# A change to a kernel

A Trainium2 kernel in raw Bass. Each change is traced through the code before it is run; then its result is given, and at the end why.

## The inputs

From the reference program:

~~~python
D_MODEL = 1024
BATCH = 1
SEQ = 256
DEPTH = 2
N_MIXERS = 2
SB_HEADS = 16
SB_HEAD_DIM = D_MODEL // SB_HEADS
Q_BLOCK = 128
D_RNN = (D_MODEL * 5) // 4
LRU_BLOCKS = 10
LRU_BLOCK_W = D_RNN // LRU_BLOCKS
CONV_W = 4
LRU_C = 8.0
D_FF = ((8 * D_MODEL // 3 + 127) // 128) * 128
N_SUB = 3
MACARON_W = 0.5
EPS = 1e-6
N_SB_LAYERS = (DEPTH + 1) // 2
N_LRU_LAYERS = DEPTH // 2
DEPTH_2 = 4
CHUNK = 64
N_MIXERS_2 = 3
MLA_HEADS = 16
QK_NOPE = 64
QK_ROPE = 32
V_HEAD = 64
Q_LORA = 384
KV_LORA = 256
ROPE_THETA = 10000.0
CONV_WIDTH = 31
POOL_WINDOWS = (2, 4, 8, 16)
POOL_GROUPS = len(POOL_WINDOWS)
D_FF_2 = 4 * D_MODEL
NORM_EPS = 1e-6
NEG_INF = -1e30
_first_inputs = second_inputs
_narrow_inputs = second_inputs
_drawn_inputs = setup_inputs
def setup_inputs(seed=0):
    out = dict(first_inputs(seed))
    for name, value in second_inputs(seed + 1).items():
        if name != "x":
            out[name + "_2"] = value
    return out
def setup_inputs(seed=0):
    import zlib
    import numpy as np
    out = dict(_drawn_inputs(seed))
    spreads = {}
    factors = {'lru_b_r': 4.537}
    for name, (base, spread) in spreads.items():
        noise = np.random.default_rng([zlib.crc32(name.encode()), seed]).standard_normal(out[name].shape)
        drawn = base * np.exp(spread * noise) if base else spread * noise
        out[name] = __import__('jax').numpy.asarray(drawn.astype(out[name].dtype))
    for name, factor in factors.items():
        out[name] = (out[name] * factor).astype(out[name].dtype)
    return out
~~~

## The kernel

This version passes the check below. Parts that the changes do not touch are left out, as marked.

~~~python
from contextlib import ExitStack
import numpy as np
import concourse.bass as bass
from concourse import mybir
F32 = mybir.dt.float32
F32R = mybir.dt.float32r
I32 = mybir.dt.int32
ALU = mybir.AluOpType
ACT = mybir.ActivationFunctionType
AX_X = mybir.AxisListType.X
P = 128
D = 1024
S = 256
# ... lines 14 to 16 left out
DR = 1280
NB = DR // P
# ... lines 19 to 46 left out
class Counts:
    def __init__(self):
        self.n = {}
    def get(self, what):
        return self.n.get(what, 0)
    def add(self, what, by):
        self.n[what] = self.get(what) + by
    def next(self, what):
        self.add(what, 1)
        return self.get(what) - 1
# ... lines 57 to 65 left out
def build(nc, t, out, stop=None):
    ctx = ExitStack()
    def sb(name, shape, dt=F32):
        return ctx.enter_context(nc.sbuf_tensor(name, shape, dt))
    def sem(name):
        return ctx.enter_context(nc.semaphore(name))
    with ctx:
# ... lines 73 to 87 left out
        ident = sb("ident", [P, P])
# ... lines 89 to 91 left out
        lsp = sb("lsp", [P, 6, NB])
# ... lines 93 to 142 left out
        def z_banks(m):
            return bk[:, 2 * (m % 3):2 * (m % 3) + 2, 0:384]
# ... lines 145 to 147 left out
        v = place([("lw", [P, 2 * NB, P], F32), ("lg", [P, NB, S], F32), ("lxb", [P, NB, XP], F32),
                   ("lxc", [P, NB, S], F32), ("lri", [P, NB, 2, S], F32)])
        lg, lxb, lxc, lw, lri = (v[n] for n in ("lg", "lxb", "lxc", "lw", "lri"))
        v = place([("more_hi", [P, NB - KD, S], F32R), ("more_lo", [P, NB - KD, S], F32R)])
# ... lines 152 to 160 left out
        v = place([("cu", [P, KD, UP], F32), ("cacc", [P, KD, S], F32), ("stack", [P, KD, 4, XS], F32),
                   ("quads", [P, 2, FOURS, 4, Q], F32), ("wrows", [P, 2, P], F32), ("wcols", [P, FOURS * Q], F32)])
        cu, cacc, stack, quads, wrows, wcols = (
            v[n] for n in ("cu", "cacc", "stack", "quads", "wrows", "wcols"))
# ... lines 165 to 187 left out
        bk = ctx.enter_context(nc.psum_tensor("bk", [P, 8, 512], F32))
# ... lines 189 to 197 left out
        turn_done = sem("turn_done")
        turn_read = sem("turn_read")
# ... lines 200 to 245 left out
        v_ready = sem("v_ready")
# ... lines 247 to 306 left out
        for n, kind in enumerate(kinds):
            groups = list(range(grp, min(grp + GROUPS.get(kind, 0), len(kinds))))
            late = stages[-1]["groups"][-1] if n and stages[-1]["groups"] else None
            stages.append(dict(kind=kind, n=n, c=c, w=w, hid=hid, groups=groups, late=late, nth=kinds[:n].count(kind)))
            c, w, hid, grp = c + CHUNKS[kind], w + WJOBS[kind], hid + PAIRS.get(kind, 0), grp + len(groups)
# ... lines 312 to 343 left out
                return [(lambda o: o[:, 0:2 * QL], lambda r: r[:, h * 2 * QL:(h + 1) * 2 * QL])]
            if c < 2:
                n, wide, at, cw = 2, KVL + ROPE, h * 2 * (KVL + ROPE), KVL + 2 * ROPE
                e = KVL
            else:
                n, wide, at, cw = (2 - h) * 4, NOPE + ROPE, h * 8 * (NOPE + ROPE), P
                e = NOPE
            o3 = lambda o: o[:, 0:n * cw].rearrange("p (a b) -> p a b", b=cw)
            r3 = lambda r: r[:, at:at + n * wide].rearrange("p (a b) -> p a b", b=wide)
            f = ROPE // 2
            return [(lambda o: o3(o)[:, :, 0:wide], lambda r: r3(r)),
                    (lambda o: o3(o)[:, :, wide:wide + f], lambda r: r3(r)[:, :, e + f:e + ROPE]),
                    (lambda o: o3(o)[:, :, wide + f:wide + ROPE], lambda r: r3(r)[:, :, e:e + f])]
        def sq_pair(q):
            return (sig, ev)[q // 2][:, q % 2, :, :]
        def sq_of(j):
            return sq_pair(j // 2)[:, j % 2, :]
        def mod_out(w):
            return bk[:, 4 * (w % 2) + 1, S:S + MODC // P]
        MEAN_CONV = 2 * sum(z["kind"] == "mla" for z in stages[:8]) + 1
        X_END = 4 * len(kinds) + 4
        def lru_t(n):
            return tmp[:, n, :] if n < KD else sig[:, 0, n - KD, :]
        def mod_of(g):
            return (t["mod_w"][g // 3], g % 3 * MODC) if g < 6 else (t["ada_w_2"][(g - 6) // 2], (g - 6) % 2 * MODC)
        def mod_bias(g):
            return col("mod_b", 24 * g, 24) if g < 6 else col("ada_b_2", 24 * (g - 6), 24)
        def is_free(eng, w, i=0):
            eng.wait_ge(bank_free[w % 2], w // 2 + 1 + i)
        def is_read(eng, w, i=0):
            eng.wait_ge(bank_free[w % 2], w // 2 + 2 + i)
        def is_done(eng, c, i=0):
            eng.wait_ge(piece_used, OPS + 2 * c + 8 * i)
        def job_banks(w, n=4, width=S):
            return bk[:, 4 * (w % 2):4 * (w % 2) + n, 0:width]
        def turned_x(w, j):
# ... lines 380 to 385 stand in the diff
            return bk[:, 4 * (w % 2):4 * (w % 2) + 4, :].rearrange("p b n -> p (b n)")[:, 0:n]
        block = ctx.enter_context(nc.Block())
        @block.sync
        def _(sp):
            def chunk(c, src, view, i=0):
                sp.wait_ge(lo_ready, 2 * c + 2 + 8 * i)
                sp.dma_start(view(raw[:, c % RAWS, :]), src).then_inc(landed[c % RAWS], 16)
            def plain(c, w, kt, n, col0, i=0):
                chunk(c, w[kt * P:(kt + n) * P, :][:, bass.ds(col0, 512)].rearrange("(k p) m -> p k m", p=P),
                      lambda r: r[:, 0:n * 512].rearrange("p (k m) -> p k m", m=512), i)
            def some(c, w, kt, n, col0, wide):
                chunk(c, w[kt * P:(kt + n) * P, col0:col0 + wide].rearrange("(k p) m -> p k m", p=P),
                      lambda r: r[:, 0:n * wide].rearrange("p (k m) -> p k m", m=wide))
            def narrow(c, w, col0, i=0):
                chunk(c, w[:, bass.ds(col0, 256)].rearrange("(k p) m -> p k m", p=P),
                      lambda r: r.rearrange("p (k m) -> p k m", m=256), i)
            for name, count in vec[:2]:
                sp.dma_start(rows[ROW[name]:ROW[name] + count, 0, :], vectors[name][:, :]).then_inc(c_loaded, 16)
            for u in range(UNITS):
                if u >= FIRSTS:
                    sp.wait_ge(mod_used, 2 + u - FIRSTS + 1)
                w, at = mod_of(0)
                sp.dma_start(first_mod[:, u % FIRSTS, :], w[u // 2 * P:u // 2 * P + P, at + u % 2 * MODW:at + (u % 2 + 1) * MODW])\
                    .then_inc(first_landed[u % FIRSTS], 16)
            for st in stages:
                c = st["c"]
                if st["kind"] == "ffn1":
                    wg, wd = t["ffn_w_gu"][st["n"] // 3, st["n"] % 3 // 2], t["ffn_w_down"][st["n"] // 3, st["n"] % 3 // 2]
                    with sp.Fori(0, 5) as i:
                        for b in range(4):
                            narrow(c + b, wg, (2 * i + b // 2) * 256 + b % 2 * F1, i)
                    for b in range(2):
                        narrow(c + 20 + b, wg, 10 * 256 + b * F1)
                    for m in range(2):
                        for k in range(6):
                            plain(c + 22 + 6 * m + k, wd, 4 * k, min(4, 22 - 4 * k), 512 * m)
                elif st["kind"] == "sb":
# ... lines 423 to 427 left out
                elif st["kind"] == "lru":
                    for b in range(10):
# ... lines 430 to 439 left out
                        if b == 1:
                            is_done(sp, c)
                            for g, name in enumerate(("lru_w_r", "lru_w_i")):
                                sp.dma_start(lw[:, g * NB:(g + 1) * NB, :], t[name][0].rearrange("n k j -> k n j"))\
# ... lines 444 to 483 left out
        def _(pool):
# ... lines 485 to 526 left out
            pool.memset(ident[:, :], 0.0).then_inc(pool_step, 1)
            pool.wait_ge(pool_step, 1)
            pool.affine_select(out=ident[:, :], in_=ident[:, :], compare_op=ALU.not_equal, fill=1.0, base=0,
# ... lines 530 to 558 left out
            for st in stages:
# ... lines 560 to 590 left out
                elif st["kind"] == "conv":
# ... lines 592 to 595 left out
                    pool.memset(wrows[:, :, :], 0.0).then_inc(wrows_zero, 1)
                    pool.wait_ge(wrows_zero, 2)
                    taps = t["conv_w_dw_2"][0]
                    for f in range(FOURS):
                        n = min(4, WIDTH - 4 * f)
                        pool.dma_start(wrows[Q * (f % 4):Q * (f % 4) + Q, f // 4, 0:Q * n].rearrange("p (i c) -> p i c", c=Q),
# ... lines 602 to 649 left out
                elif st["kind"] == "lru":
                    pool.memset(lxb[:, :, 0:TAPS - 1], 0.0).then_inc(xb_zero, 1)
                    for n in range(NB):
# ... lines 653 to 655 left out
                    for n in range(NB):
# ... lines 657 to 662 left out
        def _(act):
# ... lines 664 to 687 left out
            def partly(i, o, bias=None):
                act.wait_ge(ss_ready, k.get("ss"))
                act.wait_ge(pre_ready, k.get("pre"))
# ... lines 691 to 693 left out
            def tokens_inverse(i, o, bias=None):
                act.wait_ge(ss_ready, k.get("ss"))
                act.wait_ge(pre_ready, k.get("pre"))
# ... lines 697 to 730 left out
            def root(w, scale=1.0):
                inverse_root(job_flat(w, S), scale)
# ... lines 733 to 754 left out
            def y_square(g, w, i):
# ... lines 756 to 760 left out
                if i >= 2:
                    act.wait_ge(ss_ready, k.get("ss"))
# ... lines 763 to 769 left out
            def y_tail(g, w, c):
                act.preload_act_table_set("natural_log_exp_and_others")
                act.wait_ge(t_ready, 4 * g + 2)
                act.wait_ge(ss_ready, k.get("ss"))
# ... lines 774 to 782 left out
            def heads_out(n, bank=4):
                if n >= 0 and n % 2 == 0 and n // 2 < HEADS // 2:
                    act.wait_ge(o_done, k.next("o") + 1)
                    act.activation(a_hi[:, n // 2, :], bk[:, bank + n // 2 % 2, 0:S], ACT.Copy).then_inc(ohi_ready, 1)
            act.dma_start(x[:, :, :], t["x"][0].rearrange("(b p) d -> p b d", p=P)).then_inc(x_landed, 16)
            act.wait_ge(consts, 1)
            act.wait_ge(turn_read, 1)
# ... lines 790 to 796 left out
            act.wait_ge(turn_read, 2)
            act.activation(lsp[:, 0, :], col("lru_lambda", 0, NB), ACT.Abs).then_inc(cact_ready, 1)
# ... lines 799 to 803 left out
            for st in stages:
# ... lines 805 to 815 left out
                if st["kind"] == "ffn2":
                    def relu(w, c, i, e):
                        is_done(act, c + 1 + e, i)
                        act.activation(sig[:, e, :, :], job_banks(w)[:, 2 * e:2 * e + 2, :], ACT.Relu).then_inc(sig_ready, 1)
# ... lines 820 to 835 left out
                elif st["kind"] == "mla":
# ... lines 837 to 842 left out
                    act.activation(sq_pair(0), job_banks(w, 2), ACT.Square).then_inc(sq_ready, 2)
                    pieces(p + 6, p + 8)
                    inverse_root(job_banks(w)[:, 3, :], D / KVL)
# ... lines 846 to 850 left out
                    act.activation(sq_pair(1), job_banks(w + 1, 2), ACT.Square).then_inc(sq_ready, 2)
                    act.activation(sq_pair(2)[:, 0, :], job_banks(w + 1)[:, 2, :], ACT.Square).then_inc(sq_ready, 1)
                    act.activation(cn[:, 0:3, :], job_banks(w + 1, 3), ACT.Copy).then_inc(cq_out, 1)
# ... lines 854 to 856 left out
                    inverse_root(job_banks(w + 1)[:, 3, :], D / QL)
                    for b in range(2):
                        kv_job = w + 2 + 2 * b
                        act.wait_ge(kv_done, 4 * nth + 2 * b + 1)
                        for e in range(2):
                            ins = act.activation(kf[0:NOPE, 8 * b + e:8 * b + 8:2, :],
                                                 job_banks(kv_job)[NOPE * e:NOPE * e + NOPE], ACT.Copy)
# ... lines 864 to 867 left out
                        act.activation(mvt[:, :, 512 * b:512 * b + 512], job_banks(kv_job + 1, 2, 512), ACT.Copy)\
# ... lines 869 to 873 left out
                    for b in range(4):
# ... lines 875 to 877 left out
                        act.activation(qf[0:NOPE, 4 * b:4 * b + 4, :], job_banks(w + 6 + b)[0:NOPE], ACT.Copy)\
# ... lines 879 to 882 left out
                    o0 = k.get("o")
                    m0, zb, ob = HEADS // 2 * nth, 4 * (w % 2), 4 - 4 * (w % 2)
                    for m in range(HEADS // 2 + 4):
                        if m < HEADS // 2:
# ... lines 887 to 889 left out
                            for n in (2 * m, 2 * m + 1):
                                for a in range(2):
                                    s = slice(P * a, P + 2 * P * a)
                                    ins = act.activation(two(mp, m)[:, n % 2, s], bk[:, zb + 2 * (m % 2) + n % 2, s], ACT.Exp,
# ... lines 894 to 898 left out
                        if 2 <= m < HEADS // 2 + 2:
# ... lines 900 to 903 left out
                            act.activation(mpt[:, 2 * (h % 2):2 * (h % 2) + 2, :], bk[:, ob:ob + 2, 0:384], ACT.Copy)\
# ... lines 905 to 910 left out
                elif st["kind"] == "conv":
                    for b in range(4):
                        pieces(p + 4 + 4 * b, p + 8 + 4 * b)
                        is_done(act, c + 1 + 2 * b)
                        for e in range(2):
                            ins = act.activation(sig[:, b % 2, e, :], job_banks(w + b)[:, e, :], ACT.Sigmoid,
# ... lines 917 to 945 left out
                elif st["kind"] == "ffn1":
                    n = st["hid"]
                    def gated(w, slot, pair, i=0):
                        act.activation(sig[:, slot, :, :], job_banks(w, 2), ACT.Silu).then_inc(sig_ready, 1)
# ... lines 950 to 965 left out
                elif st["kind"] == "sb":
                    for b in range(4):
                        pieces(p + 4 + 4 * b, p + 8 + 4 * b)
                        is_done(act, c + 2 + 2 * b)
                        act.activation(qk[:, 4 * b:4 * b + 4, :], job_banks(w + b), ACT.Copy,
                                       scale=DH ** -0.5 if b < 2 else 1.0).then_inc(bank_free[(w + b) % 2], 1)
                        if b == 2:
                            act.wait_ge(later_made, 1)
                            act.activation(ident_r[:, :], ident[:, :], ACT.Copy)
                            act.activation(sb_mr[:, :], sb_m[:, :], ACT.Copy).then_inc(mask_ready, 1)
                    for b in range(2):
                        pieces(p + 20 + 4 * b, p + 24 + 4 * b)
                        is_done(act, c + 10 + 2 * b)
                        act.activation(vt[:, :, 512 * b:512 * b + 512], job_banks(w + 4 + b, 2, 512), ACT.Copy)\
# ... lines 980 to 1001 left out
                elif st["kind"] == "lru":
                    for b in range(5):
                        pieces(p + 4 + 4 * b, p + 8 + 4 * b)
                        is_done(act, c + 2 + 2 * b)
                        banks = job_banks(w + b)
# ... lines 1007 to 1021 left out
                    for n in range(NB):
                        act.wait_ge(ri_done, n + 1)
                        ri = bk[:, (4 * ((w + 3) % 2) + n) % 8, :]
# ... lines 1025 to 1027 left out
                    for n in range(NB):
# ... lines 1029 to 1032 left out
                    for n in range(NB):
                        act.wait_ge(v_ready, n + 1)
# ... lines 1035 to 1040 left out
        def _(pe):
# ... lines 1042 to 1054 left out
            def by_feature(w, act_from=None):
                def go(wh, wl, xh, xl, first, last):
                    if first and act_from is not None:
                        first_feature([(job_banks(w)[:, m, :], wh[:, P * m:P * m + P], wl[:, P * m:P * m + P])
                                       for m in range(4)], act_from)
                        return None
                    for m in range(4):
                        o = job_banks(w)[:, m, :]
# ... lines 1063 to 1068 left out
            def by_token(w):
                def go(wh, wl, xh, xl, first, last):
                    for b in range(2):
                        o = job_banks(w, 2, 512)[:, b, :]
# ... lines 1073 to 1078 left out
            def job(c, w, i, xs, kt0, kts, ready, outs=None, tail=None):
                is_free(pe, w, i)
# ... lines 1081 to 1099 left out
            def keep_busy(bank, n):
                for _ in range(n):
                    pe.matmul(bank[:, 0:P], one1[:, :], one1[:, :], start=True, stop=True)
            def turn_x(w):
                n = 5 * k.next("passages")
                for b in range(2):
                    for j in range(KD):
# ... lines 1107 to 1110 left out
                        ins = pe.transpose(turned_x(w, j)[:, P * b:P * b + P], xt[:, b, P * j:P * j + P], ident[:, :])
# ... lines 1112 to 1121 left out
            def first_gate_up(c, w, act_from, early):
                if not early:
                    gate_up(c, w, 0, act_from=act_from)
                    return
                is_free(pe, w)
                for q in range(2):
                    p = 2 * c + q
                    pe.wait_ge(lo_ready, 2 * RAWS + p + 3)
                    for r in range(4):
                        f = 4 * q + r
                        if f == 0:
                            first_feature([(job_banks(w)[:, m, :], *(z[:, (p + m // 2 * 2) % OPS, P * (m % 2):P * (m % 2) + P]
# ... lines 1134 to 1136 left out
                        for m in range(4):
                            o, s = job_banks(w)[:, m, :], 256 * r + P * (m % 2)
# ... lines 1139 to 1143 left out
            def gate_up(c, w, i, second=None, act_from=None):
                is_free(pe, w, i)
                for q in range(4):
                    p = 2 * c + q
                    pe.wait_ge(lo_ready, 2 * RAWS + p + 1 + 8 * i)
                    for r in range(4):
                        f = q % 2 * 4 + r
                        if act_from is not None and q == 0 and f == 0:
                            first_feature([(job_banks(w)[:, m, :], *(z[:, p % OPS, P * m:P * m + P] for z in (w_hi, w_lo)))
                                           for m in range(2)], act_from)
                            continue
                        if act_from is not None and q < 2:
                            pe.wait_ge(act_ready, act_from + f + 1)
                        for m in range(2):
                            o = job_banks(w)[:, q // 2 * 2 + m, :]
                            wh, wl = (z[:, p % OPS, 256 * r + P * m:256 * r + P * m + P] for z in (w_hi, w_lo))
                            pe.matmul(o, wh, a_hi[:, f, :], start=(f == 0), stop=False)
                            pe.matmul(o, wh, a_lo[:, f, :], start=False, stop=False)
                            ins = pe.matmul(o, wl, a_hi[:, f, :], start=False, stop=(f == KD - 1))
                    ins.then_inc(piece_used, 1)
                    if second is not None and q == 1:
                        second()
            def mean(w, src, n, ready=None):
                is_free(pe, w)
                for j in range(n):
# ... lines 1169 to 1172 left out
                    ins = pe.matmul(job_flat(w, S), ones[:, :], src(j), start=(j == 0), stop=(j == n - 1))
# ... lines 1174 to 1177 left out
            def heads_of(m, v, wts, ready, bank=4):
                pe.wait_ge(*ready)
                if m >= 2:
                    pe.wait_ge(oact_ready, k.get("oact") + m - 1)
                for a in range(2):
                    for e in range(2):
                        o, h = bk[DH * e:DH * e + DH, bank + m % 2, :], 2 * m + e
# ... lines 1185 to 1192 left out
            def turn(w, blocks):
                is_free(pe, w)
                for j, b in enumerate(blocks):
                    r = b.shape[0]
                    ins = pe.transpose(job_flat(w, 2048)[:, P * j:P * j + r], b, ident[0:r, 0:r])
                ins.then_inc(turn_done, 1)
                k.add("turn", 1)
            def mod_sum(g, w):
                is_free(pe, w)
# ... lines 1202 to 1206 left out
                k.add("turn", 1)
            def turned():
                pe.wait_ge(turn_read, k.get("turn"))
# ... lines 1210 to 1212 left out
            turn(0, [rows[0:2 * KD, 0, :]])
            turned()
            pe.wait_ge(loaded, 16 * NLOADS)
            turn(0, [rows[0:min(P, NROW - P * j), j, :] for j in range(1, NPT)])
            turned()
            pe.wait_ge(pos_ready, 1)
            pe.wait_ge(consts, 4)
            for j in range(2):
                pe.matmul(bk[:, 0, j:j + 1], rrow[:, j, :], one1[0:1, 0:1], start=True, stop=True)
            pe.matmul(bk[:, 2, 0:S], one1[0:1, :], pos_f[:, :], start=True, stop=True).then_inc(rope_in, 1)
            turn_x(0)
            mod_sum(0, 0)
            turned()
            pe.wait_ge(rope_read, 1)
            for st in stages:
# ... lines 1228 to 1232 left out
                elif g:
                    is_free(pe, w)
                    keep_busy(job_banks(w)[:, 3, :], 16 if after(g) == "post" else 6)
                if g:
                    turn_x(w)
                turned()
                nq = act_base[g]
                act_in = lambda f: (act_ready, nq + f + 1)
                first_in = lambda f: act_in(f) if f else (ahi_ready, KD * k.get("ahi") + 1)
                if st["kind"] == "ffn2":
                    first_gate_up(c, w, nq, early(g))
                    turned()
                    gate_up(c + 2, w + 1, 0)
                    with pe.Fori(1, 4) as i:
                        for b in range(2):
                            gate_up(c + 2 * b, w + b, i)
                    job(c + 16, w + 8, 0, H, 0, F2 // P, lambda f: (hid_ready, 2 + st["hid"] + f // 2 + 1), by_token(w + 8))
                    job(c + 24, w + 9, 0, H, 0, F2 // P, None, by_token(w + 9), tail=True)
                elif st["kind"] == "mla":
                    C = (lambda f: cn_hi[:, f, :], lambda f: cn_lo[:, f, :])
                    nc_ = 3 * st["nth"]
                    def by_columns(w, starts):
                        def go(p, r, f, xs, first, last):
                            wh, wl = (z[:, p % OPS, :] for z in (w_hi, w_lo))
                            xh, xl = (z(f) for z in xs)
                            for m, a in enumerate(starts(r)):
                                o = job_banks(w)[:, m, :]
# ... lines 1260 to 1270 left out
                    for n, (width, starts) in enumerate(((KVL + 2 * ROPE, (0, P, KVL - NOPE)), (QL, (0, P, 2 * P)))):
                        is_free(pe, w + n)
                        go = by_columns(w + n, lambda r: [r * width + a for a in starts])
                        for q in range(4):
                            p = 2 * (c + 2 * n) + q
                            pe.wait_ge(lo_ready, 2 * RAWS + p + 1)
                            for r in range(2):
                                if n == 0 and q + r == 0:
                                    first_feature([(job_banks(w)[:, m, :], w_hi[:, p % OPS, a:a + P], w_lo[:, p % OPS, a:a + P])
# ... lines 1280 to 1285 left out
                            if n and q == 0:
                                c_mean(job_banks(w)[:, 3, :], [sq_pair(0)[:, j, :] for j in range(2)])
                        turned()
                    pe.wait_ge(cn_ready, nc_ + 1)
                    for b in range(2):
                        p = 2 * (c + 4 + b)
                        j = w + 2 + 2 * b
                        is_free(pe, j)
                        for r in range(2):
# ... lines 1295 to 1297 left out
                            for m in range(4):
                                o, s = job_banks(j)[:, m, :], slice(P * m, P * m + P)
# ... lines 1300 to 1303 left out
                        is_free(pe, j + 1)
                        if b == 0:
                            c_mean(job_banks(w + 1)[:, 3, :], [sq_pair(1 + j // 2)[:, j % 2, :] for j in range(3)])
                        for a in range(2):
                            for r in range(2):
                                wh, wl = (z[:, (p + r) % OPS, 512:] for z in (w_hi, w_lo))
                                xh, xl = (z(3 + r)[:, P * a:P * a + P] for z in C)
                                o = job_banks(j + 1, 2, 512)[:, a, :]
# ... lines 1312 to 1317 left out
                    for b in range(4):
                        is_free(pe, w + 6 + b)
# ... lines 1320 to 1326 left out
                                ins = go(p, r, 2 * q + r, C, q == 0 and r == 0, q == 1)
                            ins.then_inc(piece_used, 1)
                    is_read(pe, w + 8)
                    pe.wait_ge(kr_ready, nth + 1)
                    m0, zb, ob = HEADS // 2 * nth, 4 * (w % 2), 4 - 4 * (w % 2)
                    def later_keys(z):
                        return z.rearrange("p (b q) -> p b q", q=P // 2)[:, 1:6:4, :]
                    for m in range(HEADS // 2 + 4):
                        if m < HEADS // 2:
                            pe.wait_ge(qf_ready, 4 * nth + m // 2 + 1)
                            if m >= 2:
                                pe.wait_ge(p_ready, m0 + m - 1)
                            for e in range(2):
                                n, o = 2 * m + e, bk[:, zb + 2 * (m % 2) + e, 0:384]
                                pe.matmul(o[:, 0:P], qf[:, n, 0:P], kf[:, n, 0:P], start=True, stop=True)
                                pe.matmul(o[:, P:384], qf[:, n, P:S], kf[:, n, :], start=False, stop=True, skip_group_check=True)
                                ins = pe.matmul(later_keys(o), unseen_r[:, 0:P], later_keys(unseen_r[:, P:512]), start=False, stop=True,
                                                skip_group_check=True)
                            ins.then_inc(s_done, 1)
                        if 2 <= m < HEADS // 2 + 2:
                            h = m - 2
                            if h == 0:
                                is_read(pe, w + 9)
                            pe.wait_ge(pn_ready, m0 + h + 1)
                            if h >= 1:
                                pe.wait_ge(pt_ready, m0 + h)
                            for e in range(2):
                                for a in range(3):
                                    ins = pe.transpose(bk[:, ob + e, P * a:P * a + P],
                                                       two(mp, h)[:, e, P * a:P * a + P], ident[:, :])
                            ins.then_inc(pt_done, 1)
                        if m >= 4:
                            h = m - 4
                            heads_of(h, mvt, [mpt[:, 2 * (h % 2) + e, :] for e in range(2)], (pt_ready, m0 + h + 1), ob + 2)
                    pe.wait_ge(oact_ready, k.get("oact"))
                    job(c + 10, w + 10, 0, A, 0, KD, None, by_token(w + 10))
# ... lines 1363 to 1377 stand in the diff
                    def part_mean(js, last=False):
                        for j in js:
                            pe.wait_ge(conv_act, j + 1)
                            ins = pe.matmul(job_flat(w + 5, S), ones[:, :], cacc[:, j, :], start=(j == 0),
                                            stop=(last and j == js[-1]))
                        if last:
                            ins.then_inc(mean_done, 1)
                    is_free(pe, w + 4)
                    for n in range(KD):
                        if n == 4:
                            is_free(pe, w + 5)
                        if n == KD - 1:
                            part_mean(range(4))
                        if n % 2 == 0:
                            pe.wait_ge(stacked[n // 2], 16 * 16)
                        pe.wait_ge(quads_made, n + 1)
                        for f in range(FOURS):
                            for j in range(4):
                                ins = pe.matmul(conv_out(w, n)[Q * j:Q * j + Q, :], quads[:, n % 2, f, j, :],
                                                stack[:, n, j, 4 * f:4 * f + S], start=(f == 0), stop=(f == FOURS - 1))
# ... lines 1398 to 1403 stand in the diff
                    pe.wait_ge(lo_ready, 2 * RAWS + 2 * c + 2)
                    for q in range(4):
                        if q % 2 == 0:
                            is_free(pe, w + q // 2)
                        pe.wait_ge(act_ready, nq + 2 * q + 2)
                        for b in range(2):
                            o, s = y_bank(w + q // 2, b, 256 * q, 256 * q + 256), slice(P * b, P * b + P)
                            for r in range(2):
                                wh, wl = (z[:, (2 * c + r) % OPS, 256 * q:256 * q + 256] for z in (w_hi, w_lo))
                                xh, xl = a_hi[:, 2 * q + r, s], a_lo[:, 2 * q + r, s]
                                pe.matmul(o, xh, wh, start=(r == 0), stop=False)
                                pe.matmul(o, xh, wl, start=False, stop=False)
                                ins = pe.matmul(o, xl, wh, start=False, stop=(r == 1))
                            ins.then_inc(pool_done, 1)
                    pe.wait_ge(pool_done, KD)
                    pe.sem_inc(piece_used, 2)
                elif st["kind"] == "ffn1":
                    first_gate_up(c, w, nq, early(g))
                    turned()
                    gate_up(c + 2, w + 1, 0)
                    with pe.Fori(1, 4) as i:
                        for b in range(2):
                            gate_up(c + 2 * b, w + b, i)
                    for b in range(8, 11):
                        gate_up(c + 2 * b, w + b, 0, second=(lambda: mod_sum(st["groups"][0], w + 10)) if b == 9 else None)
                        turned()
                    job(c + 22, w + 11, 0, H, 0, 22, lambda f: (hid_ready, 2 + st["hid"] + f // 2 + 1), by_token(w + 11))
                    job(c + 28, w + 12, 0, H, 0, 22, None, by_token(w + 12), tail=True)
                elif st["kind"] == "sb":
                    for i in range(2):
                        for b in range(2):
                            job(c + 2 * b, w + b, i, A, 0, KD, first_in if i + b == 0 else None,
                                by_feature(w, nq) if i + b == 0 else None)
                            turned()
                    for b in range(2):
                        job(c + 8 + 2 * b, w + 4 + b, 0, A, 0, KD, None, by_token(w + 4 + b))
# ... lines 1440 to 1450 left out
                                pe.matmul(z_banks(m)[:, e, 0:S], qk[r, KD + m, 0:P], qk[r, m, :], start=True, stop=True)
                            for e, r in enumerate(rows_of):
                                pe.matmul(z_banks(m)[:, e, S:384], qk[r, KD + m, P:S], qk[r, m, P:S], start=False, stop=True,
                                          skip_group_check=True)
                            for e in range(2):
                                o = z_banks(m)[:, e, :]
                                ins = pe.matmul(own_keys(o), ident_r[:, :], own_keys(sb_mr[:, :]), start=False, stop=True,
                                                skip_group_check=True)
                            ins.then_inc(z_done, 1)
                        if 1 <= m <= HEADS // 2:
                            pe.wait_ge(sp_ready, m)
                            for e in range(2):
                                o, s = z_banks(m - 1)[:, e, :], two(sb_s, m - 1)[:, e, :]
                                pe.matmul(o[:, 0:S], tri[:, :], s[:, 0:S], start=False, stop=True, skip_group_check=True)
                                pe.matmul(o[:, P:S], mone[:, :], s[:, S:384], start=False, stop=True, skip_group_check=True)
                                ins = pe.matmul(o[:, S:384], tri[:, :], s[:, S:384], start=False, stop=True,
                                                skip_group_check=True)
                            ins.then_inc(suf_done, 1)
                        if m >= 2:
                            heads_of(m - 2, vt, [two(sb_w, m - 2)[:, e, :] for e in range(2)], (e_ready, m - 1), 6)
                    pe.wait_ge(oact_ready, HEADS // 2)
                    job(c + 12, w + 6, 0, A, 0, KD, None, by_token(w + 6))
                    job(c + 14, w + 7, 0, A, 0, KD, None, by_token(w + 7), tail=True)
                elif st["kind"] == "lru":
                    for b in range(5):
                        job(c + 2 * b, w + b, 0, A, 0, KD, first_in if b == 0 else None, by_feature(w, nq) if b == 0 else None)
                        turned()
                    is_read(pe, w + 3)
                    pe.wait_ge(lw_landed, 32)
                    for n in range(NB):
                        if n == 4:
                            is_read(pe, w + 4)
                        pe.wait_ge(xc_ready, n + 1)
                        if n >= 8:
                            pe.wait_ge(ri_ready, n - 7)
                        ri = bk[:, (4 * ((w + 3) % 2) + n) % 8, :]
                        pe.matmul(ri[:, 0:S], lw[:, n, :], lxc[:, n, :], start=True, stop=True)
# ... lines 1488 to 1493 stand in the diff
        def _(dve):
            k = Counts()
            dve.sem_inc(lo_ready, 2 * RAWS)
            dve.sem_inc(mod_used, 2)
            dve.sem_inc(hid_ready, 2)
            def own(ins):
                ins.then_inc(dve_step, 1)
                return k.next("step") + 1
            def own_wait(n):
                dve.wait_ge(dve_step, n)
            def pieces(a, b, i=0):
                for p in range(a, b):
                    c = p // 2
                    if p >= NPIECE or p - 1 in double:
                        continue
                    dve.wait_ge(hi_ready, p + 1 + 8 * i)
                    for o, r in split(p):
                        ins = dve.tensor_tensor(o(w_lo[:, p % OPS, :]), r(raw[:, c % RAWS, :]),
                                                o(w_hi[:, p % OPS, :].bitcast(F32)), ALU.subtract)
                    ins.then_inc(lo_ready, 2 if p in double else 1)
            def mod_add(g, r, h):
                cc = cact[:, 0:KD] if g < 6 else cact[:, KD:2 * KD]
                if g == 0:
                    u = 2 * r + h
                    src = first_mod[:, u % FIRSTS, :]
                    dve.wait_ge(first_landed[u % FIRSTS], 16 * (u // FIRSTS + 1))
                else:
                    src = mod_raw[:, h, :]
                    dve.wait_ge(mod_landed[h], 16 * (UNITS // 2 * (g - 1) + r + 1))
                dve.wait_ge(mod_used, UNITS * g + 2 * r + h + 1)
                a = mod_acc[:, h * MODW:(h + 1) * MODW]
                if g and isinstance(r, int) and r == 0:
                    dve.wait_ge(mod_folded, 2 * g - 1 + h)
                if isinstance(r, int) and r == 0:
                    dve.tensor_scalar(a, src, cc[:, 0:1], None, ALU.mult).then_inc(mod_used, 1)
                    return
                dve.scalar_tensor_tensor(out=a, in0=src, scalar=cc[:, bass.ds(r, 1)],
# ... lines 1531 to 1536 left out
            def turn_in(dst, w, n):
                dve.wait_ge(turn_done, k.next("turn") + 1)
                dve.tensor_copy(dst, job_flat(w, n)).then_inc(turn_read, 1)
            def mod_finish(g, w):
                dve.wait_ge(turn_done, k.next("turn") + 1)
                dve.tensor_tensor(mv[:, g, :], mod_out(w), mod_bias(g), ALU.add).then_inc(turn_read, 1)
                dve.wait_ge(turn_read, k.get("turn"))
# ... lines 1544 to 1554 left out
            def inverse():
                s = k.get("rms") % 2
# ... lines 1557 to 1645 left out
            def heads_out(n, bank=4):
                if n >= 0 and n % 2 == 0 and n // 2 < HEADS // 2:
                    m = n // 2
                    dve.wait_ge(ohi_ready, k.next("ohi") + 1)
                    dve.tensor_tensor(a_lo[:, m, :], bk[:, bank + m % 2, 0:S], a_hi[:, m, :].bitcast(F32),
                                      ALU.subtract).then_inc(oact_ready, 1)
            dve.wait_ge(consts, 1)
            for j in range(4):
                s = slice(32 * j, 32 * j + 32)
                ins = dve.tensor_copy(stripes[s, :], ident[s, s])
# ... lines 1656 to 1669 left out
            def decay_ends():
                r, s = lsp[:, 2, :], lsp[:, 0, :]
                own_wait(own(dve.scalar_tensor_tensor(out=s, in0=s, scalar=2.0, in1=r, op0=ALU.mult, op1=ALU.mult)))
                own_wait(own(dve.tensor_scalar(r, col("lru_lambda", 0, NB), -1.0, 0.0, ALU.mult, ALU.max)))
# ... lines 1674 to 1676 left out
            def angles():
                dve.wait_ge(rope_in, 1)
                own_wait(own(dve.tensor_copy(rcol[:, :], bk[:, 0, 0:2])))
                ang, tr, red = rs[:, 0, :], rs[:, 1, :], rs[:, 2, :]
                dve.tensor_scalar(ang, bk[:, 2, 0:S], rcol[:, 0:1], None, ALU.mult).then_inc(rope_read, 1)
# ... lines 1682 to 1716 left out
            for st in stages:
# ... lines 1718 to 1751 left out
                elif st["kind"] == "mla":
# ... lines 1753 to 1758 left out
                    def c_norm(name, first, count, src, last=None):
# ... lines 1760 to 1766 left out
                        if last is not None:
                            dve.wait_ge(c_normed, k.get("cn") + 1)
# ... lines 1769 to 1778 left out
                    dve.tensor_tensor(a, job_banks(w)[R, 2, :], rope[R, :], ALU.mult)
                    own_wait(own(dve.tensor_tensor(b_, job_banks(w)[S_, 2, :], rope[S_, :], ALU.mult)))
# ... lines 1781 to 1783 left out
                    c_norm("mla_kv_norm_g_2", 3, 2, lambda j: job_banks(w)[:, j, :], (bank_free[w % 2], 1))
# ... lines 1785 to 1798 left out
                    def queries(b):
                        dve.wait_ge(nope_out, 4 * nth + b + 1)
                        dve.tensor_tensor(qf[NOPE:P, 4 * b:4 * b + 4, :], job_banks(w + 6 + b)[NOPE:P],
# ... lines 1802 to 1810 left out
                    for m in range(HEADS // 2 + 5):
                        if m < HEADS // 2:
                            dve.wait_ge(s_done, m0 + m + 1)
                            for a in range(2):
                                ins = dve.tensor_reduce(top[:, 2 * m:2 * m + 2, a:a + 1],
                                                        bk[:, zb + 2 * (m % 2):zb + 2 * (m % 2) + 2, P * a:P + 2 * P * a],
# ... lines 1817 to 1822 left out
                        heads_out(2 * (m - 5), ob + 2)
                        if 1 <= m <= HEADS // 2:
                            h = m - 1
                            dve.wait_ge(p_ready, m0 + h + 1)
                            own_wait(own(dve.reciprocal(part[:, 2 * h:2 * h + 2, :], total[:, 2 * h:2 * h + 2, :])))
                            for e in range(2):
                                for a in range(2):
                                    s = two(mp, h)[:, e, P * a:P + 2 * P * a]
                                    ins = dve.tensor_scalar(s, s, part[:, 2 * h + e, a:a + 1], None, ALU.mult)
                            ins.then_inc(pn_ready, 1)
                            if m <= 2:
                                pieces(p + 21 + m, p + 22 + m)
                            if m in (2, 3, 5, 6):
                                unit(6 + (2, 3, 5, 6).index(m))
                    for j in range(3):
                        unit(10 + j)
                        pieces(p + 24 + j, p + 25 + j)
                    first_half(g, w + 10, c + 12)
                    unit(13)
                    pieces(p + 27, p + 28)
                    unit(14)
                    pieces(p + 28, p + 29)
                    unit(15)
                    pieces(p + 29, p + 31)
                    second_half(g, w + 11, c + 14)
                    post(g)
                elif st["kind"] == "conv":
                    dve.wait_ge(cu_zero, 1)
                    def quad(n):
                        if n >= 2:
                            dve.wait_ge(dw_done, n - 1)
                        taps = wcols[:, :].rearrange("p (f t) -> p f t", t=Q)[:, :, 4 * n:4 * n + 4]
                        dve.tensor_tensor(quads[:, n % 2, :, :, :], taps.unsqueeze(3).to_broadcast([P, FOURS, 4, Q]),
                                          stripes[:, :].unsqueeze(1).unsqueeze(1).to_broadcast([P, FOURS, 4, Q]), ALU.mult)\
                            .then_inc(quads_made, 1)
                    for b in range(4):
                        for h in range(4):
# ... lines 1860 to 1867 stand in the diff
                        is_done(dve, c + 2 + 2 * b)
                        dve.wait_ge(csig_ready, b + 1)
                        for e in range(2):
                            ins = dve.scalar_tensor_tensor(
                                out=cu[:, 2 * b + e, WIDTH - 1:], in0=job_banks(w + b)[:, 2 + e, :],
                                scalar=col("conv_b_pw1_2", 2 * b + e),
                                in1=sig[:, b % 2, e, :], op0=ALU.add, op1=ALU.mult)
                        ins.then_inc(cu_ready, 1)
                        dve.wait_ge(cu_ready, b + 1)
                        dve.sem_inc(bank_free[(w + b) % 2], 1)
                    for n in range(2, KD):
                        quad(n)
                    dve.wait_ge(mean_done, MEAN_CONV)
                    for q in range(4):
                        dve.tensor_tensor(tmp[:, 2 * q:2 * q + 2, :], cacc[:, 2 * q:2 * q + 2, :],
                                          job_flat(w + 5, S).unsqueeze(1).to_broadcast([P, 2, S]), ALU.subtract)\
                            .then_inc(xc2_ready, 1)
                    iv = inverse()
                    dve.wait_ge(xc2_ready, 4)
                    for j in range(KD + 2):
                        if j < KD:
                            dve.scalar_tensor_tensor(out=tmp[:, j, :], in0=tmp[:, j, :], scalar=col("conv_ln_g_2", j), in1=iv,
                                                     op0=ALU.mult, op1=ALU.mult).then_inc(ln_ready, 1)
                        if j >= 2:
                            dve.wait_ge(ln_hi, j - 1)
                            dve.tensor_tensor(a_lo[:, j - 2, :], tmp[:, j - 2, :], a_hi[:, j - 2, :].bitcast(F32),
                                              ALU.subtract).then_inc(act_ready, 1)
                    pieces(p + 20, p + 23)
                    dve.wait_ge(row_in, 32)
                    first_half(g, w + 5, c + 10)
                    pieces(p + 23, p + 27)
                    second_half(g, w + 6, c + 12)
                    post(g)
                elif st["kind"] == "pool":
                    dve.wait_ge(h_ready, k.get("h") + KD)
                    src, dst = ph, pa
                    step = None
# ... lines 1905 to 1926 left out
                elif st["kind"] == "ffn1":
                    def product(w, c, slot, n, i=0):
# ... lines 1929 to 1931 left out
                        dve.tensor_tensor(ev[:, slot, :, :], sig[:, slot, :, :], job_banks(w)[:, 2:4, :], ALU.mult)\
# ... lines 1933 to 1992 left out
                elif st["kind"] == "lru":
# ... lines 1994 to 2013 left out
                    for n in range(NB):
                        dve.wait_ge(a_ready, n + 1)
                        step[n] = own(dve.tensor_tensor(lri[:, n, 0, :], lxb[:, n, 0:S], lxb[:, n, 0:S], ALU.mult))
                    for n in range(NB):
                        own_wait(step[n])
                        dve.scalar_tensor_tensor(out=lri[:, n, 0, :], in0=lri[:, n, 0, :], scalar=1.0,
                                                 in1=lru_t(n), op0=ALU.add, op1=ALU.mult).then_inc(v_ready, 1)
                    for i in range(NB + 3):
                        n = i
                        if n < NB:
# ... lines 2024 to 2027 left out
                        if 0 <= n < NB:
# ... lines 2029 to 2032 left out
                        if 0 <= n < NB:
# ... lines 2034 to 2036 left out
                        if 0 <= n < NB:
# ... lines 2038 to 2062 left out
~~~

## The check

Each version is built for the chip and then run in the instruction-level simulator with its race detector on. The run must end, and the outputs must be finite and agree with the reference within bounds. A version can fail by a data race, a semaphore race, a deadlock, NaN or inf, wrong values, a read of memory that it has not written, or a refusal by the build. The simulator fills memory that was never written with NaN and refuses most reads of bytes that still belong to an earlier tile.

## Change 1, to the kernel above

~~~diff
--- before.py
+++ after.py
@@ -380,6 +380,8 @@
             return bk[:, 4 * ((w + 1) % 2) + j // 2, S * (j % 2):S * (j % 2) + S]
         def conv_out(w, n):
             return bk[:, 4 * (w % 2) + n % 7 if n % 7 < 4 else 4 * ((w + 1) % 2) + n - 3, 0:S]
+        def taps_turned(w):
+            return bk[:, 4 * (w % 2) + 3, S:S + 2 * P]
         def y_bank(w, b, a, e):
             return bk[:, 4 * (w % 2) + b, a % 512:a % 512 + e - a]
         def job_flat(w, n):
@@ -1363,15 +1365,14 @@
                     job(c + 12, w + 11, 0, A, 0, KD, None, by_token(w + 11), tail=True)
                 elif st["kind"] == "conv":
                     first_gate_up(c, w, nq, early(g))
-                    turned()
                     is_free(pe, w + 1)
                     pe.wait_ge(wrows_landed, 16 * FOURS)
                     for h in range(2):
-                        ins = pe.transpose(job_flat(w + 1, 2 * P)[:, P * h:P * h + P], wrows[:, h, :], ident[:, :])
+                        ins = pe.transpose(taps_turned(w + 1)[:, P * h:P * h + P], wrows[:, h, :], ident[:, :])
                     ins.then_inc(turn_done, 1)
                     k.add("turn", 1)
+                    gate_up(c + 2, w + 1, 0)
                     turned()
-                    gate_up(c + 2, w + 1, 0)
                     with pe.Fori(1, 2) as i:
                         for b in range(2):
                             gate_up(c + 2 * b, w + b, i)
@@ -1398,6 +1399,7 @@
                         ins.then_inc(dw_done, 1)
                     part_mean(range(4, KD), last=True)
                     y_mean(w + 6)
+                    keep_busy(job_banks(w + 5)[:, 3, :], 16)
                     job(c + 8, w + 5, 0, A, 0, KD, lambda f: (act_ready, nq + KD + f + 1), by_token(w + 5))
                     job(c + 10, w + 6, 0, A, 0, KD, None, by_token(w + 6), tail=True)
                 elif st["kind"] == "pool":
@@ -1488,6 +1490,9 @@
                         pe.matmul(ri[:, S:2 * S], lw[:, NB + n, :], lxc[:, n, :], start=True, stop=True)\
                             .then_inc(ri_done, 1)
                     pe.wait_ge(ri_ready, NB)
+                    is_free(pe, w + 5)
+                    pe.wait_ge(v_ready, NB)
+                    keep_busy(job_banks(w + 5)[:, 3, :], 24)
                     job(c + 10, w + 5, 0, A, 0, NB, lambda f: (lact_ready, f + 1), by_token(w + 5))
                     job(c + 13, w + 6, 0, A, 0, NB, None, by_token(w + 6), tail=True)
         @block.vector
@@ -1860,8 +1865,9 @@
                             pieces(p + 4 + 4 * b + h, p + 5 + 4 * b + h)
                         if b == 0:
                             dve.wait_ge(turn_done, k.next("turn") + 1)
-                            dve.tensor_copy(wcols[:, :], job_flat(w + 1, 2 * P)).then_inc(turn_read, 1)
-                        if b == 3:
+                            dve.tensor_copy(wcols[:, :], taps_turned(w + 1)).then_inc(turn_read, 1)
+                        if b == 2:
+                            dve.wait_ge(turn_read, k.get("turn"))
                             dve.wait_ge(stripes_made, 1)
                             quad(0)
                             quad(1)
~~~

### Trace

1. The hunks in order.
- Hunk 1: new view `taps_turned(w)`, bank `4 * (w % 2) + 3`, fp32 columns 256 to 511.
- Hunk 2 (TensorE, conv): the first `turned()` goes; the two tap transposes write `taps_turned(w + 1)`; `gate_up(c + 2, w + 1, 0)` moves ahead of the remaining `turned()`. Touches `turn_read`, `turn_done`, the banks of job `w + 1`.
- Hunk 3 (TensorE, conv): `keep_busy` with 16 matmuls into `job_banks(w + 5)[:, 3, :]` after `y_mean(w + 6)`.
- Hunk 4 (TensorE, lru): `is_free(pe, w + 5)`, a wait `v_ready >= NB`, `keep_busy` with 24 matmuls.
- Hunk 5 (VectorE, conv): the copy into `wcols` reads `taps_turned(w + 1)`; `quad(0)`, `quad(1)` move from `b == 3` to `b == 2`, behind a new wait on `turn_read`.

2. Shape of the new view. `S:S + 2 * P` is 256:512, and `bk` is `[P, 8, 512]`, so it lies inside one bank. Transpose `h = 0` writes columns 256 to 383, `h = 1` writes 384 to 511, both fp32. `wcols` is `[P, FOURS * Q]` and took `2 * P` columns before; the width is still 256. Both transposes precede `ins.then_inc(turn_done, 1)`, and VectorE waits `turn_done` before the copy, so every byte read has been written.

3. The bank in numbers. Take `w` even: job `w + 1` owns banks 4 to 7, and `taps_turned(w + 1)` is bank 7. For `w` odd the banks are 0 to 3 and the view is bank 3. In both cases it is the bank of `job_banks(w + 1)[:, 3, :]`, whose columns are 0 to 255. The bytes are disjoint; the bank and all 128 partitions are shared.

4. What `gate_up(c + 2, w + 1, 0)` writes. The output is `job_banks(w)[:, q // 2 * 2 + m, :]`. With `w` even: `q = 0, 1` write banks 4 and 5; `q = 2, 3` write banks 6 (`m = 0`) and 7 (`m = 1`). The first matmul into bank 7 is at `q = 2, r = 0, m = 1`, with `f = 0` and `start=True`. It is gated by `pe.wait_ge(lo_ready, 2 * RAWS + p + 1 + 8 * i)` with argument chunk `c + 2`, so piece number `2c + 4 + q`, which is `2c + 6` for `q = 2`.

5. Is the copy out of bank 7 finished before TensorE writes bank 7? Before the change `turned()` stood between the transposes and `gate_up`, so the copy was complete before any matmul of job `w + 1`. Now `turned()` comes after the whole `gate_up`. The waits left inside `gate_up` are `is_free(pe, w, i)`, already met by the `is_free(pe, w + 1)` just above, and `lo_ready`. `act_from` is `None`, so no `act_ready` wait applies.

6. Does `lo_ready` carry the order? On VectorE, trip `b = 0` runs `pieces(p + 4 + h, p + 5 + h)` for `h = 0..3`, and only after that loop come `dve.wait_ge(turn_done, ...)` and the `tensor_copy`. The line that sets the stage's `p` is left out; `job` and `gate_up` number pieces as `2 * c + q`, and the offsets 4 per `b` match two chunks per job, which gives pieces `2c + 4` to `2c + 7`, those of job `w + 1`. Each ends with `ins.then_inc(lo_ready, ...)`. All four increments that release `q = 0..3` are issued before the copy in VectorE's stream. The increment that releases `q = 2` therefore says nothing about the copy. The pieces issued after the copy, `2c + 8` onward at `b = 1`, feed the `Fori` trip, which stands behind `turned()`.

7. The consequence. TensorE's matmuls into bank 7, columns 0 to 255, for `q = 2, 3` (8 values of `f`, 3 matmuls each, 24 in all) and VectorE's read of bank 7, columns 256 to 511, have no semaphore between them in either direction. The copy is ordered only after the transposes; the matmuls only after pieces `2c + 6` and `2c + 7`. The Trainium skill, page "PSUM — Partial Sum Buffer", states that two engines on one bank and quadrant collide even at disjoint columns, and that PSUM is to be guarded by bank, not by address. The timing also invites overlap: VectorE issues the copy directly after piece `2c + 7`, the moment at which TensorE is released for `q = 3` and may still be in `q = 2`. This is an unordered PSUM bank conflict on every schedule.

8. Data in the view. The same page says a first matmul clears the written-bits of the bank but not the data, so `start=True` at `q = 2` leaves the transposed taps in columns 256 to 511 intact. The transposes finish before the accumulation in bank 7 opens, since matmuls complete in program order. Values would survive; the fault of step 7 is the bank access, not an overwrite.

9. The removed first `turned()`. It waited `turn_read >= k.get("turn")`. The stage prologue has `turned()` just before `nq = act_base[g]`, and the printed lines of `first_gate_up` add nothing to the `turn` count, so the removed wait repeated a value already passed. Lines 1134 to 1136 and 1139 to 1143 are left out. The counts `turn_done` and `turn_read` each gain one from the tap transposes and their copy, as before.

10. The earlier quads. At `b == 2`, `dve.wait_ge(turn_read, k.get("turn"))` waits on the copy's own completion, which closes the same-engine read of `wcols`. The increment comes from `b == 0`, earlier in the same stream, so it cannot block. `stripes_made` is still waited on. `quad(0)` and `quad(1)` write slots 0 and 1 of `quads`, first read behind `quads_made >= n + 1`. Whether `quads` overlays bytes still live at `b == 2` depends on `place`, whose body is left out.

11. `keep_busy` in conv. It writes columns 0 to 127 of bank 3 of job `w + 5`; for `w` even that is bank 7. `conv_out(w, n)` gives banks 0, 1, 2, 3 for `n = 0..3`, then `4 + n - 3` = 5, 6, 7 for `n = 4, 5, 6`, and bank 0 for `n = 7`. Bank 7 held output `n = 6`. `part_mean(range(4, KD), last=True)` waits `conv_act >= j + 1` up to 8, so that output has been read before `keep_busy`. The mean sits in `job_flat(w + 5, S)`, bank 4, untouched. `is_free(pe, w + 5)` passed at `n == 4`. The bank is clear for these matmuls on the printed lines; `y_mean` is left out.

12. `keep_busy` in lru. `w + 5` has the parity of `w + 3`, so the target is the bank of `ri` at `n = 3`, base `+ 3`. `pe.wait_ge(ri_ready, NB)` precedes it and covers all ten reads. `is_free(pe, w + 5)` is the first wait of `job` repeated earlier. `v_ready` reaches 10 through the VectorE loop that depends on `a_ready`, and the following job waits on `lact_ready`, later in the same chain, so no cycle forms. `by_token` uses only the first two banks of the job.

13. Weighing. The shapes are legal, the counts agree, and both `keep_busy` calls are closed by `conv_act` and `ri_ready`. The one fault shown by the printed lines is step 7: the `tensor_copy` from `taps_turned(w + 1)` against the `q = 2, 3` matmuls of `gate_up(c + 2, w + 1, 0)` in the same bank, with `turned()` now behind them. It holds on every schedule. The remaining doubt is whether the detector judges PSUM by bank or by byte, since the columns are disjoint. The forecast is a data race, reported as a PSUM bank conflict in the conv stage.

Verdict before the run: it fails with a data race (chance of passing: 17 in 100).

### Result

The version failed with a data race.

~~~text
PsumBankConflict: PSUM bank conflict (core 0): PE WRITE(bk) and the earlier DVE READ(bk) both use PSUM bank 3, partitions 0-31, and nothing orders them: the earlier instruction is DVE instruction #1227 and engine PE is only synchronized with DVE instructions through #1225.
Prior Instruction I-20626 : DVE TensorCopy wait:S[turn_done]>=15 out=[dt.float32@wcols_78_set:[[256, 128], [1, 256]]] in=[dt.float32@bk_set+1792:[[4096, 128], [1, 256]]]  update:S[turn_read]++1
Current Instruction I-13634 :  PE Matmult out=[dt.float32@bk_set+1536:[[4096, 128], [1, 256]]] in=[dt.float32r@a_hi_set:[[2048, 128], [1, 256]], dt.float32r@w_hi_set+2176:[[4096, 128], [1, 128]]] start_tensor_calc=True stop_tensor_calc=False tile_size=(128, 128) tile_position=(0, 0) 
~~~

## Trying a fix

Steps 5 to 7 found it. PE's write at `bk_set+1536` is bank 3, columns 0 to 255, reached at `q = 2`, `m = 1`; DVE instruction #1227 is the `wcols` copy at `bk_set+1792`, columns 256 to 511. PE was synchronized only through #1225. A `turn_read` wait must come before `q = 2`.

~~~diff
--- before.py
+++ after.py
@@ -1372,6 +1372,5 @@
                     ins.then_inc(turn_done, 1)
                     k.add("turn", 1)
-                    gate_up(c + 2, w + 1, 0)
-                    turned()
+                    gate_up(c + 2, w + 1, 0, second=turned)
                     with pe.Fori(1, 2) as i:
                         for b in range(2):
~~~

`second` runs after `q = 1`, so `turn_read` orders the copy before every write of the view's bank, while `q = 0, 1` use two other banks. The copy needs no matmul of this job: in the original order it finished before all of them, so no cycle should form. The counts stay the same. The remaining risk is a hidden fault in the earlier quads, whose placement is left out, or in the two `keep_busy` calls, whose banks look closed. Chance of passing: 82 in 100.

The patched version passed the check.

The run confirms that the race is gone and that no other fault followed; the patched version was not run on a chip. The patch cures the fault. It gives up the overlap of the copy with `q = 2, 3` and keeps it for `q = 0, 1`. The forecast's "every write of the view's bank" is too wide: the two transposes write that bank before the copy. The earlier quads and both `keep_busy` calls were not tested alone.

## Why change 1 failed

Two engines on one PSUM bank and quadrant need a semaphore between them even at disjoint columns. The rule comes from the message and the Trainium skill, page "PSUM — Partial Sum Buffer", which reports an error status and wrong reads on trn2, so a run on a chip could go wrong if the copy and these matmuls overlap in time. Before the change, `turned()` ahead of `gate_up` kept them apart.

The trace in hindsight. Steps 5 to 7 decided it and hold, and step 4 named the reported matmul, `q = 2, r = 0, m = 1`. The message settles the doubt of step 13: the detector judges by bank, not by byte, and the bank is 3, the odd-`w` case of step 3. Step 6 inferred the stage's `p` from a left-out line; steps 9, 10 and 11 leaned on left-out lines of `first_gate_up`, `place` and `y_mean`. Steps 11 and 12 also took it as given that `conv_act` and `ri_ready` are raised only after the reads of those banks; the lines that raise them are left out. The words "Values would survive" in step 8 hold for the contents of the bank only: on trn2 a read that collides with a matmul's write mostly returns wrong data. The patched version passed with the view still at columns 256 to 511, so only the order was missing.

To carry over. When a wait such as `turned()` is moved later so that matmuls overlap a VectorE read of PSUM, list the banks those matmuls write before the wait. Spare columns of a bank are safe to read only if semaphores order the read against TensorE's writes to the same bank and quadrant, either before them or after them.
